# A change to a kernel

A Trainium2 kernel in Tile. Each change is traced through the code before it is run; then its result is given, and at the end why.

## The inputs

From the reference program:

~~~python
D_MODEL = 1024
BATCH = 1
SEQ = 512
DEPTH = 1
HEAD_DIM = 64
RWKV_HEADS = 8
ATTN_HEADS = 8
RWKV_WIDTH = RWKV_HEADS * HEAD_DIM
ATTN_WIDTH = ATTN_HEADS * HEAD_DIM
D_MIX = RWKV_WIDTH + ATTN_WIDTH
DECAY_RANK = 64
ICLR_RANK = 64
MOBA_BLOCK = 256
MOBA_TOPK = 3
Q_CHUNK = 32
RMS_EPS = 1e-6
GN_EPS = 64e-5
NEG = -1e30
N_RWKV_COLS = 3 * RWKV_WIDTH + DECAY_RANK + ICLR_RANK
N_ATTN_COLS = 3 * ATTN_WIDTH
D_IN_PROJ = N_RWKV_COLS + N_ATTN_COLS + D_MIX
RWKV_SPLITS = (RWKV_WIDTH, 2 * RWKV_WIDTH, 3 * RWKV_WIDTH, 3 * RWKV_WIDTH + DECAY_RANK)
kernel_name = "hymba_rwkv7_moba_alibi_sandwich"
_drawn_inputs = setup_inputs
def setup_inputs(seed: int = 0) -> dict:
    key = jax.random.key(seed)
    ks = jax.random.split(key, 16)
    L, D = DEPTH, D_MODEL
    nrm = jax.random.normal
    return {
        "x": nrm(ks[0], (BATCH, SEQ, D), jnp.float32),
        "g_pre": 1.0 + 0.05 * nrm(ks[1], (L, D), jnp.float32),
        "w_in": nrm(ks[2], (L, D, D_IN_PROJ), jnp.float32) * D ** -0.5,
        "tshift_mu": jax.random.uniform(ks[3], (L, N_RWKV_COLS), jnp.float32),
        "w0": jax.random.uniform(ks[4], (L, RWKV_WIDTH), jnp.float32, -6.0, 1.0),
        "w2": nrm(ks[5], (L, DECAY_RANK, RWKV_WIDTH), jnp.float32) * 0.5 * DECAY_RANK ** -0.5,
        "a0": 0.1 * nrm(ks[6], (L, RWKV_WIDTH), jnp.float32),
        "a2": nrm(ks[7], (L, ICLR_RANK, RWKV_WIDTH), jnp.float32) * 0.5 * ICLR_RANK ** -0.5,
        "k_k": 0.85 + 0.05 * nrm(ks[8], (L, RWKV_WIDTH), jnp.float32),
        "k_a": 1.0 + 0.05 * nrm(ks[9], (L, RWKV_WIDTH), jnp.float32),
        "r_k": 0.1 * nrm(ks[10], (L, RWKV_HEADS, HEAD_DIM), jnp.float32),
        "lnx_w": 1.0 + 0.05 * nrm(ks[11], (L, RWKV_WIDTH), jnp.float32),
        "lnx_b": 0.02 * nrm(ks[12], (L, RWKV_WIDTH), jnp.float32),
        "w_out": nrm(ks[13], (L, D_MIX, D), jnp.float32) * D_MIX ** -0.5,
        "g_post": 1.0 + 0.05 * nrm(ks[14], (L, D), jnp.float32),
    }
def setup_inputs(seed=0):
    import zlib
    import numpy as np
    out = dict(_drawn_inputs(seed))
    spreads = {}
    factors = {'w2': 3.408, 'lnx_b': 4.393}
    for name, (base, spread) in spreads.items():
        noise = np.random.default_rng([zlib.crc32(name.encode()), seed]).standard_normal(out[name].shape)
        drawn = base * np.exp(spread * noise) if base else spread * noise
        out[name] = __import__('jax').numpy.asarray(drawn.astype(out[name].dtype))
    for name, factor in factors.items():
        out[name] = (out[name] * factor).astype(out[name].dtype)
    return out
~~~

## The kernel

This version passes the check below.

~~~python
import math
from contextlib import ExitStack, nullcontext
import concourse.bass as bass
import concourse.tile as tile
from concourse import mybir
from concourse.masks import make_identity
from concourse._compat import with_exitstack
F32 = mybir.dt.float32
F32R = mybir.dt.float32r
I32 = mybir.dt.int32
AF = mybir.ActivationFunctionType
ALU = mybir.AluOpType
AX = mybir.AxisListType
PSUM = bass.MemoryType.PSUM
DRAM = bass.MemoryType.DRAM
T = 512
D = 1024
HD = 64
C = 64
NCH = T // C
NP = 4
NH = 8
KT = D // 128
NB = T // 128
RMS_EPS = 1e-6
GN_EPS = 64e-5
NEG = -1e30
HALF_DECAY = 0.5 * math.exp(-0.5)
MU, W0, A0, KK, KA, LNW, LNB, RK, GP = 0, 13, 17, 21, 25, 29, 33, 37, 41
NPRM = 49
T_BUFS, AT_BUFS = 7, 3
PS = {"p": 2, "s": 3, "c": 2, "r": 1}
WARM = 9
PLAN = "k1 r1 k2 r2 k3 r3 v1 v2 v3 V q0 c0 G4 G5 q1 c1 G6 G7 q2 c2 G0 G1 q3 c3 G2 G3"
MM = 232.0
@with_exitstack
def hybrid_layer(ctx, tc, x, xt, params, ranks, w_in, w_v, w_out, g_post, out):
    nc = tc.nc
    cst = ctx.enter_context(tc.tile_pool(name="cst", bufs=1))
    big = ctx.enter_context(tc.tile_pool(name="big", bufs=1))
    wp = ctx.enter_context(tc.tile_pool(name="wp", bufs=3))
    tp = ctx.enter_context(tc.tile_pool(name="tp", bufs=1))
    sm = ctx.enter_context(tc.tile_pool(name="sm", bufs=2))
    dr = ctx.enter_context(tc.tile_pool(name="dr", bufs=1, space=DRAM))
    pm = ctx.enter_context(tc.tile_pool(name="pm", bufs=2, space=PSUM))
    taken = {}
    def kept(pool, dims, dt, tag, name, bufs):
        t = pool.tile([128, *dims], dt, tag=tag, name=name, bufs=bufs)
        taken.setdefault((id(pool), tag), []).append(t.tensor.name)
        return t
    def slot(tag, *dims, dt=F32):
        return big.tile([128, *dims], dt, tag=tag, name=f"{tag}_{'r' if dt is F32R else 'f'}")
    def ring(tag, bufs, *dims, dt=F32):
        return kept(tp, dims, dt, tag, tag, bufs)
    def t2(*dims):
        return ring("t", T_BUFS, *(dims or (T,)))
    def at(*dims):
        return ring("at", AT_BUFS, *(dims or (T,)))
    def mps(tag="c"):
        return kept(pm, (512,), F32, tag, "ps_" + tag, PS[tag])
    def small(name, *shape, bufs=2):
        return sm.tile([128, *shape], F32, name=name, tag=name, bufs=bufs)
    def acp(out, in_, scale=1.0):
        nc.scalar.activation(out, in_, AF.Copy, scale=scale)
    def vcp(out, in_):
        nc.vector.tensor_copy(out, in_)
    def flat(m):
        return m.rearrange("p a b -> p (a b)")
    def mm(*args, **kw):
        return tc.keep_in_program_order(nc.tensor.matmul(*args, **kw))
    def tr(out, in_):
        return tc.keep_in_program_order(nc.tensor.transpose(out, in_, ident))
    clock, flows = [0.0], []
    def begin(gen):
        ns, wait = next(gen)
        clock[0] += ns
        flows.append([clock[0] + wait, gen])
    def side(limit):
        n = 0
        for f in list(flows):
            while n < limit and f in flows and f[0] <= clock[0]:
                try:
                    ns, wait = next(f[1])
                except StopIteration:
                    flows.remove(f)
                    break
                clock[0] += ns
                f[0] = clock[0] + wait
                n += ns > 0
    def stream(gen, limit=3):
        for ns in gen:
            clock[0] += ns
            side(limit)
    def drain(done=lambda: not flows):
        while not done():
            clock[0] = max(clock[0], min(f[0] for f in flows))
            side(1)
    def load_w(src):
        raw = wp.tile([128, 512], F32, tag="wraw", name="wraw")
        nc.sync.dma_start(raw, src)
        return raw
    xr = [slot(n, 4, T) for n in ("AR1", "BT1")]
    prm = cst.tile([128, NPRM], F32, name="prm")
    nc.sync.dma_start(prm, params)
    wr = [slot(n, 4, T) for n in ("BT0", "BQ")]
    wh, wl = ([slot(f"Am{i + j}", 4, T, dt=F32R) for j in (0, 2)] for i in range(2))
    def load_v(k):
        raw = wp.tile([128, 512], F32, tag="wraw", name="wraw")
        nc.sync.dma_start(raw.rearrange("p (i c) -> p i c", i=2),
                          w_v[:, k // 2, :, 256 * (k % 2):256 * (k % 2) + 256].rearrange("i p c -> p i c"))
        return raw
    def load_x(k):
        nc.sync.dma_start(xr[k // 4][:, k % 4, :], xt[128 * k:128 * k + 128, :])
    def load_first(j, g, c0=0, c1=512):
        for i, n in enumerate(((12, 4), (0, 8))[j]):
            nc.sync.dma_start(wr[j][:, 2 * g + i, c0:c1], w_in[n, :, 512 * g + c0:512 * g + c1])
    load_x(0)
    load_first(0, 0, 0, 128)
    load_x(1)
    load_first(0, 0, 128, 512)
    load_x(2)
    load_x(3)
    load_first(0, 1)
    for k in range(4, KT):
        load_x(k)
    for g in range(2):
        load_first(1, g)
    keep = cst.tile([128, 2 * NCH, 32], mybir.dt.bfloat16, name="keep")
    nc.vector.memset(keep, 1.0)
    nc.vector.memset(keep[:, :, 0:1], 0.0)
    ps = mps()
    for _ in range(WARM):
        mm(ps, flat(keep[:, 0:4]), flat(keep), start=True, stop=True)
    cols = cst.tile([128, 4], F32, name="cols")
    eps = cols[:, 0:1]
    for i, v in enumerate((RMS_EPS, -HALF_DECAY, 0.5, -0.5)):
        nc.vector.memset(cols[:, i:i + 1], v)
    warm = cst.tile([128, 1], F32, name="warm")
    nc.scalar.activation(warm, eps, AF.Sqrt)
    ident = cst.tile([128, 128], F32, name="ident")
    make_identity(nc, ident)
    ones = cst.tile([128, 1], F32, name="ones")
    nc.vector.memset(ones, 1.0)
    bones = t2(128)
    nc.vector.memset(bones, 0.0)
    nc.vector.memset(bones[0:64, 0:64], 1.0)
    nc.vector.memset(bones[64:128, 64:128], 1.0)
    bones_r = cst.tile([128, 128], F32R, name="bones_r")
    nc.vector.tensor_copy(bones_r, bones)
    ends = cst.tile([128, 2], F32, name="ends")
    nc.vector.tensor_copy(ends, bones[:, 0:128:64])
    mask = cst.tile([128, 2, C], mybir.dt.bfloat16, name="mask")
    nc.vector.memset(mask, 1.0)
    for g in range(2):
        for i, op in enumerate((ALU.is_gt, ALU.is_ge)):
            blk = mask[64 * g:64 * g + 64, i, :]
            nc.gpsimd.affine_select(out=blk, in_=blk, pattern=[[1, C]], compare_op=op,
                                    fill=0.0, base=0, channel_multiplier=-1)
    dist = cst.tile([128, 10, 128], mybir.dt.bfloat16, name="dist")
    alibi = cst.tile([128, NH, NB], F32, name="alibi")
    tri = cst.tile([128, 2, 128], mybir.dt.bfloat16, name="tri")
    def attn_constants():
        for b in range(NB):
            o = b * (b + 1) // 2
            nc.gpsimd.iota(dist[:, o:o + b + 1, :], pattern=[[128, b + 1], [1, 128]], base=-256,
                           channel_multiplier=0, allow_small_or_imprecise_dtypes=True)
            nc.gpsimd.affine_select(out=dist[:, o + b, :], in_=dist[:, o + b, :], pattern=[[-1, 128]],
                                    compare_op=ALU.is_ge, fill=256.0 * NEG, base=0, channel_multiplier=1)
        nc.gpsimd.iota(alibi[:, 0, :], pattern=[[128, NB]], base=-256, channel_multiplier=1,
                       allow_small_or_imprecise_dtypes=True)
        for h in range(NH - 1, -1, -1):
            nc.vector.tensor_scalar(alibi[:, h, :], alibi[:, 0, :], 2.0 ** -(h + 1), None, ALU.mult)
        nc.vector.tensor_copy(tri[:, 0, :], ident)
        nc.gpsimd.memset(tri[:, 1, :], NEG)
        nc.gpsimd.affine_select(out=tri[:, 1, :], in_=tri[:, 1, :], pattern=[[-1, 128]], compare_op=ALU.is_gt,
                                fill=0.0, base=0, channel_multiplier=1)
    attn_constants()
    def col(i):
        return prm[:, i:i + 1]
    def halves(raw, eng):
        hi = wp.tile([128, 512], F32R, tag="whi", name="whi")
        lo = wp.tile([128, 512], F32R, tag="wlo", name="wlo")
        acp(hi, raw)
        eng.tensor_sub(lo, raw, hi.bitcast(F32))
        return hi, lo
    parts, todo = {}, []
    def weights(n):
        for m in range(n, min(n + 3, len(todo))):
            if m not in parts:
                src, eng = todo[m]
                parts[m] = halves(load_v(src[1]) if isinstance(src, tuple) else load_w(src), eng)
        return parts[n]
    def product(ps, ws, g, q):
        w, h = ((ws[0], xhi), (ws[1], xhi), (ws[0], xlo))[q]
        for k in range(4):
            mm(ps, w[:, k * 128:(k + 1) * 128], h[4 * g + k], start=(g + q + k == 0), stop=(g == 1 and q == 2 and k == 3))
    xhi_t, xlo_t = slot("xhi", KT, T, dt=F32R), slot("xlo", KT, T, dt=F32R)
    xhi, xlo = [xhi_t[:, k, :] for k in range(KT)], [xlo_t[:, k, :] for k in range(KT)]
    def split_first(j, g, c0=0, c1=512):
        for i in range(2):
            m = 2 * g + i
            acp(wh[j][:, m, c0:c1], wr[j][:, m, c0:c1])
            nc.vector.tensor_sub(wl[j][:, m, c0:c1], wr[j][:, m, c0:c1], wh[j][:, m, c0:c1].bitcast(F32))
    for k in range(KT):
        xk = xr[k // 4][:, k % 4, :]
        if k == 0:
            split_first(0, 0, 0, 128)
        if k == 1:
            split_first(0, 0, 128, 512)
        if k == 4:
            split_first(0, 1)
        nc.scalar.activation(xhi[k], xk, AF.Copy, scale=col(GP + k))
        nc.vector.scalar_tensor_tensor(xlo[k], xk, col(GP + k), xhi[k].bitcast(F32), ALU.mult, ALU.subtract)
    for g in range(2):
        split_first(1, g)
    first = [mps(t) for t in "ppss"]
    def first_two(j, k0=0, k1=KT):
        for k in range(k0, k1):
            for i in range(2):
                m, cs = 2 * (k // 4) + i, slice(k % 4 * 128, k % 4 * 128 + 128)
                for n, (w, h) in enumerate(((wh[j], xhi), (wl[j], xhi), (wh[j], xlo))):
                    mm(first[2 * j + i], w[:, m, cs], h[k], start=(k == 0 and n == 0), stop=(k == KT - 1 and n == 2))
    first_two(0)
    sums = None
    for k in range(KT):
        xk = xr[k // 4][:, k % 4, :]
        sq = t2()
        if k == 0:
            nc.gpsimd.tensor_mul(sq, xk, xk)
        else:
            nc.scalar.activation(sq, xk, AF.Square)
        if k:
            nc.vector.tensor_add(sums, sums, sq)
        else:
            sums = sq
    first_two(1, 0, 2)
    omm = cst.tile([128, 13], F32, name="omm")
    nc.vector.tensor_scalar(omm, prm[:, MU:MU + 13], -1.0, 1.0, ALU.mult, ALU.add)
    hprm = cst.tile([128, 16], F32, name="hprm")
    nc.vector.tensor_scalar(hprm[:, 0:8], prm[:, W0:W0 + 8], 0.5, None, ALU.mult)
    nc.vector.tensor_scalar(hprm[:, 8:12], prm[:, KA:KA + 4], 0.5, None, ALU.mult)
    nc.vector.tensor_scalar(hprm[:, 12:16], prm[:, KA:KA + 4], -0.5, 1.0, ALU.mult, ALU.add)
    ps = mps()
    for b in range(NB):
        mm(ps[:, b:b + 1], sums[:, 128 * b:128 * b + 128], ones, start=True, stop=True)
    ss = small("ss", NB, bufs=1)
    nc.scalar.activation(ss, ps[:, 0:NB], AF.Sqrt, scale=1.0 / D, bias=eps)
    nc.vector.reciprocal(ss, ss)
    rn = t2(NB, 128)
    nc.vector.tensor_copy(rn, ss.unsqueeze(2).to_broadcast([128, NB, 128]))
    first_two(1, 2, 5)
    ps = mps()
    for b in range(NB):
        tr(ps[:, 128 * b:128 * b + 128], rn[:, b, :])
    rinv = cst.tile([128, T], F32, name="rinv")
    acp(rinv, ps)
    def shifted(ps, m):
        t, q = t2(), t2()
        nc.vector.tensor_mul(q, ps, rinv)
        acp(t, q, scale=omm[:, m:m + 1])
        nc.vector.scalar_tensor_tensor(t[:, 1:T], q[:, 0:T - 1], col(MU + m), t[:, 1:T], ALU.mult, ALU.add)
        return t
    def rsqrt(y, x):
        nc.gpsimd.tensor_tensor(y, x, cols[:, 3:4].to_broadcast(list(x.shape)), ALU.pow)
    lw = slot("V", 4, T, dt=F32R)
    la = [ring("qx", 2, T, dt=F32R) for _ in range(2)]
    def ranks_in():
        for i in range(2):
            raw = load_w(ranks[i])
            acp(lw[:, i, :], raw)
            nc.vector.tensor_sub(lw[:, 2 + i, :], raw, lw[:, i, :].bitcast(F32))
    ranks_in()
    first_two(1, 5)
    lt = shifted(first[0], 12)
    nc.scalar.activation(lt[0:64, :], lt[0:64, :], AF.Tanh)
    for i in range(2):
        src = lt[64 * i:64 * i + 64, :]
        acp(la[i][0:64, :], src)
        nc.vector.tensor_sub(la[i][64:128, :], src, la[i][0:64, :].bitcast(F32))
    dec = cst.tile([128, NCH, NP], F32, name="dec")
    bonus = [cst.tile([128, T], F32, name=f"bonus{p}") for p in range(NP)]
    AR, BT = [slot(f"AR{g}", 2, NCH, 2, C) for g in range(2)], [slot(f"BT{g}", 2, NCH, 128) for g in range(2)]
    UV = slot("UV", NCH, NH, HD)
    BKs = slot("BK", 2, NCH, 2, C)
    Am = [slot(f"Am{p}", 2, NCH, 2, C) for p in range(NP)]
    keys, bon, paired = [None] * NP, [None] * NP, [None] * NP
    v3 = lambda t: t.rearrange("p (c t) -> p c t", t=C)
    bd = dr.tile([2, NP, 2 * NCH, 32, 32], F32, name="bd")
    qd = dr.tile([2, NP, 2 * NCH, 32, 32], F32, name="qd")
    td = dr.tile([NP, 2 * NCH, 32, 32], F32, name="td")
    def rwkv_keys(p, ps):
        g, q = p // 2, p % 2
        ar = AR[g][:, q]
        k = shifted(ps, 4 + p)
        sq = t2()
        nc.scalar.activation(sq, k, AF.Square, scale=col(KK + p))
        yield 0, 0
        th = []
        for i in range(2):
            ps = mps()
            for hl in range(2):
                mm(ps, lw[:, 2 * hl + i, 128 * p:128 * p + 128], la[i], start=(hl == 0), stop=(hl == 1))
            t = at() if i else t2()
            nc.scalar.activation(t, ps, AF.Tanh, scale=0.5, bias=hprm[:, 4 * i + p:4 * i + p + 1])
            th.append(t)
        thw, tha = th
        nc.scalar.activation(thw, thw, AF.Identity, scale=-HALF_DECAY, bias=cols[:, 1:2])
        L = t2()
        nc.vector.tensor_tensor_scan(L, flat(keep), thw, 0.0, ALU.mult, ALU.add)
        L4 = L.rearrange("p (c h t) -> p c h t", h=2, t=32)
        hl = small("hl", NCH, 1)
        nc.vector.tensor_copy(hl, L4[:, :, 0, 31:32])
        nc.vector.tensor_tensor(L4[:, :, 0, :], L4[:, :, 0, :], hl.to_broadcast([128, NCH, 32]), ALU.subtract)
        dl = small("dl", NCH, 1)
        nc.vector.tensor_add(dl[:, 0:NCH - 1], L4[:, 0:NCH - 1, 1, 31:32], hl[:, 1:NCH])
        nc.scalar.activation(dec[:, 0:NCH - 1, p:p + 1], dl[:, 0:NCH - 1], AF.Exp)
        E = ring("E", 2, NCH, C + 1)
        nc.scalar.activation(E[:, :, 0:1], hl, AF.Exp, scale=-1.0)
        nc.scalar.activation(E[:, :, 1:C + 1], L.rearrange("p (c t) -> p c t", t=C), AF.Exp)
        en = at()
        nc.scalar.activation(en, L, AF.Exp, scale=-1.0)
        yield 4 * MM, 2500
        ps = mps()
        for b in range(NB):
            mm(ps[:, 2 * b:2 * b + 2], sq[:, 128 * b:128 * b + 128], ends, start=True, stop=True)
        n2 = small("n2", 2, 2 * NB)
        nc.vector.tensor_scalar(n2[:, 0, :], ps[:, 0:2 * NB], 1e-24, None, ALU.max)
        rsqrt(n2[:, 1, :], n2[:, 0, :])
        rn = t2(2 * NB, HD)
        acp(rn, n2[:, 1, :].unsqueeze(2).to_broadcast([128, 2 * NB, HD]))
        yield 900, 2500
        ps = mps()
        for b in range(NB):
            tr(ps[:, 128 * b:128 * b + 128], flat(rn[:, 2 * b:2 * b + 2, :]))
        kkn = at()
        nc.vector.scalar_tensor_tensor(kkn, k, col(KK + p), ps, ALU.mult, ALU.mult)
        BK = BKs[:, q]
        nc.vector.scalar_tensor_tensor(ar[:, :, 0, :], v3(kkn), -1.0, E[:, :, 0:C], ALU.mult, ALU.mult)
        nc.vector.tensor_mul(kkn, kkn, en)
        gk = t2()
        nc.scalar.activation(gk, tha, AF.Identity, scale=hprm[:, 8 + p:9 + p], bias=hprm[:, 12 + p:13 + p])
        nc.vector.tensor_mul(k, k, gk)
        nc.scalar.activation(tha, tha, AF.Identity, scale=0.5, bias=cols[:, 2:3])
        while p > 1 and not paired[p - 2]:
            yield 0, 300
        nc.vector.tensor_mul(BK[:, :, 0, :], v3(kkn), v3(tha))
        nc.vector.tensor_mul(BK[:, :, 1, :], v3(k), v3(en))
        keys[p] = k, E
        yield 900, 0
    def rwkv_pairs(p, ps):
        g, q = p // 2, p % 2
        r = shifted(ps, p)
        yield 0, 0
        while keys[p] is None:
            yield 0, 300
        (k, E), BK = keys[p], BKs[:, q]
        ar, bt, am = AR[g][:, q], BT[g][:, q], Am[p]
        nc.vector.tensor_mul(ar[:, :, 1, :], v3(r), E[:, :, 1:C + 1])
        yield 0, 4000
        msk = flat(mask).unsqueeze(1).to_broadcast([128, 4, 128])
        for c0 in (0, 4):
            ps = mps("r")
            for c in range(4):
                tr(ps[:, 128 * c:128 * c + 128], flat(BK[:, c0 + c]))
            acp(bt[:, c0:c0 + 4, :], ps.rearrange("p (c n) -> p c n", c=4))
            yield 900, 0
            pe = [mps("s") for _ in range(2)]
            for c in range(4):
                for e in range(2):
                    h = slice(64 * e, 64 * e + 64)
                    mm(pe[e][:, 128 * c:128 * c + 128], flat(BK[h, c0 + c]), flat(ar[h, c0 + c]), start=True, stop=True)
            for e in range(2):
                nc.vector.tensor_mul(am[:, e, c0:c0 + 4].rearrange("p c a b -> p c (a b)"),
                                     pe[e].rearrange("p (c n) -> p c n", c=4), msk)
            if c0:
                for hf in range(2):
                    d = slice(32 * hf, 32 * hf + 32)
                    nc.sync.dma_start(bd[hf, p].rearrange("n s t -> s n t"),
                                      am[d, :, :, 0, d].rearrange("s e c t -> s (e c) t"))
                paired[p] = True
            yield 1800, 1000
        nc.vector.scalar_tensor_tensor(r, r, col(RK + p), k, ALU.mult, ALU.mult)
        rk = [ring("kx", 2, T, dt=F32R) for _ in range(2)]
        acp(rk[0], r)
        nc.vector.tensor_sub(rk[1], r, rk[0].bitcast(F32))
        yield 0, 1500
        ps = mps("r")
        for i in range(2):
            mm(ps, bones_r, rk[i], start=(i == 0), stop=(i == 1))
        acp(bonus[p], ps)
        bon[p] = True
        yield 2 * MM, 0
    def rwkv_values(p, ps):
        v = shifted(ps, 8 + p)
        yield 0, 3000
        ps = mps()
        for b in range(NB):
            tr(ps[:, 128 * b:128 * b + 128], v[:, 128 * b:128 * b + 128])
        pv = ps.rearrange("p (b n) -> p b n", b=NB)
        for s in range(2):
            acp(UV[64:128, s:NCH:2, 2 * p:2 * p + 2, :].rearrange("p b e i -> p b (e i)"), pv[64 * s:64 * s + 64])
        while not bon[p]:
            yield 900, 300
        nc.vector.tensor_mul(bonus[p], bonus[p], v)
        yield 900, 0
    ready = {}
    def rwkv_inverse():
        while not all(paired):
            yield 0, 300
        bq = slot("BQ", 2, 1024)
        B, Q = (bq[:, i, :].rearrange("n (s t) -> n s t", t=32) for i in range(2))
        for p in range(NP):
            for hf in range(2):
                n = 64 * hf + 16 * p
                nc.sync.dma_start(bq[n:n + 16, 0, :], bd[hf, p].rearrange("n s t -> n (s t)"))
        yield 0, 4500
        tm = t2()
        nc.vector.tensor_copy(Q, B)
        nc.vector.memset(bq[:, 1, 0:1024:33], 1.0)
        for u in range(1, 31):
            w = 31 - u
            t = tm[:, 0:u * w].rearrange("n (s t) -> n s t", t=w)
            nc.vector.tensor_mul(t, Q[:, 0:u, u:u + 1].to_broadcast([128, u, w]),
                                 B[:, u:u + 1, u + 1:32].to_broadcast([128, u, w]))
            nc.vector.tensor_add(Q[:, 0:u, u + 1:32], Q[:, 0:u, u + 1:32], t)
            yield 0, 800
        nc.sync.dma_start(qd.rearrange("h p n s t -> (h p n) (s t)"), bq[:, 1, :])
        nc.vector.tensor_copy(B[0:64], Q[0:64].rearrange("n s t -> n t s"))
        nc.sync.dma_start(td.rearrange("p n s t -> (p n) (s t)"), bq[0:64, 0, :])
        xq = slot("BK", 2048)[0:64].rearrange("s (p e c t) -> s p e c t", p=NP, e=2, t=32)
        nc.sync.dma_start(xq[0:32].rearrange("s p e c t -> s (p e c) t"), td.rearrange("p n s t -> s (p n) t"))
        for p in range(NP):
            for hf in range(2):
                d = slice(32 * hf, 32 * hf + 32)
                nc.sync.dma_start(Am[p][d, :, :, 0, d].rearrange("s e c t -> s (e c) t"),
                                  qd[hf, p].rearrange("n s t -> s n t"))
        yield 0, 7000
        for g in range(2):
            px = mps().rearrange("s (q c t) -> s q c t", q=2, t=32)
            for q in range(2):
                for c in range(NCH):
                    for e in range(2):
                        mm(px[64 * e + 32:64 * e + 64, q, c, :], Am[2 * g + q][0:32, e, c, 0, 32:64],
                           xq[0:32, 2 * g + q, e, c, :], start=True, stop=True)
            for e in range(2):
                (acp, vcp)[e](xq[32:64, 2 * g:2 * g + 2, e], px[64 * e + 32:64 * e + 64])
        yield 2600, 500
        for g in range(2):
            px = mps().rearrange("s (q c t) -> s q c t", q=2, t=32)
            for q in range(2):
                for c in range(NCH):
                    for e in range(2):
                        mm(px[64 * e:64 * e + 32, q, c, :], xq[32:64, 2 * g + q, e, c, :],
                           Am[2 * g + q][32:64, e, c, 0, 32:64], start=True, stop=True)
            for q in range(2):
                for e in range(2):
                    (acp, vcp)[e](Am[2 * g + q][0:32, e, :, 0, 32:64], px[64 * e:64 * e + 32, q])
        ready["inverse"] = True
        yield 2600, 800
    heads = [(h, h // 2, h % 2) for h in range(NH)]
    yt = [None]
    def rwkv_chain():
        while not ready.get("inverse"):
            yield 0, 500
        yt[0] = slot("BK", NB, NH, HD)
        rows = lambda i: slice(64 * i, 64 * i + 64)
        lo, hi = rows(0), rows(1)
        def values_in(c):
            ry = [mps("ss"[e] if c % 2 == 0 else "sr"[e])[:, 0:NP * HD].rearrange("p (q i) -> p q i", i=HD) for e in range(2)]
            for s in (1, 0):
                for h, p, e in heads:
                    mm(ry[e][rows(s), p, :], Am[p][hi, e, c, s, :], UV[hi, c, h, :], start=(p == 0), stop=False,
                       skip_group_check=True)
            return ry
        ry = values_in(0)
        yield 1200, 0
        P = None
        for c in range(NCH):
            uv, last = UV[:, c], c == NCH - 1
            if c:
                for s in (1, 0):
                    for h, p, e in heads:
                        mm(ry[e][rows(s), p, :], AR[p // 2][rows(e), p % 2, c, s, :], P[rows(e), p, :], start=False,
                           stop=(s == 0 and p == NP - 1), skip_group_check=True)
            acp(uv[lo, 0:8:2], ry[0][lo])
            vcp(uv[lo, 1:8:2], ry[1][lo])
            if not last:
                d = mps()[:, 0:NP * HD].rearrange("p (q i) -> p q i", i=HD)
                for h, p, e in heads:
                    mm(d[rows(e), p, :], BT[p // 2][hi, p % 2, c, rows(e)], UV[hi, c, h, :], start=(p == 0), stop=False,
                       skip_group_check=True)
            yield 1200 * (c > 0) + 600, 400
            u = mps()[:, 0:NP * HD].rearrange("p (q i) -> p q i", i=HD)
            for h, p, e in heads:
                mm(u[rows(e), p, :], Am[p][lo, e, c, 0, :], uv[lo, h, :], start=True, stop=True)
            acp(uv[lo, 0:8:2], u[lo])
            vcp(uv[lo, 1:8:2], u[hi])
            if not last:
                rn = values_in(c + 1)
            yield 600 + 1200 * (not last), 100
            if not last:
                for h, p, e in heads:
                    mm(d[rows(e), p, :], BT[p // 2][lo, p % 2, c, rows(e)], uv[lo, h, :], start=False,
                       stop=(p == NP - 1), skip_group_check=True)
                Pn = ring("E", 2, NCH * (C + 1))[:, 0:NP * HD].rearrange("p (q i) -> p q i", i=HD)
                if c:
                    nc.vector.tensor_add(Pn, d, P)
                nc.vector.tensor_mul(Pn, Pn if c else d, dec[:, c, :].unsqueeze(2).to_broadcast([128, NP, HD]))
                P = Pn
            for h, p, e in heads:
                mm(ry[e][hi, p, :], Am[p][lo, e, c, 1, :], uv[lo, h, :], start=False, stop=(p == NP - 1),
                   skip_group_check=True)
            for e in range(2):
                acp(yt[0][rows(c % 2), c // 2, e:8:2], ry[e][hi])
            ry = None if last else rn
            yield 1200, 700
        ready["chain"] = True
        yield from rwkv_norm()
    def rwkv_norm():
        y = yt[0].rearrange("p b h i -> p (b h) i")
        s, mean = small("gn", 2, 32, bufs=1), small("mean", 32, bufs=1)
        for i in range(4):
            hs = slice(8 * i, 8 * i + 8)
            nc.vector.tensor_reduce(mean[:, hs], y[:, hs], AX.X, ALU.add)
            nc.vector.tensor_scalar(mean[:, hs], mean[:, hs], 1.0 / HD, None, ALU.mult)
            nc.vector.tensor_sub(y[:, hs], y[:, hs], mean[:, hs].unsqueeze(2).to_broadcast([128, 8, HD]))
            sq = t2(8, HD)
            nc.scalar.activation(sq, y[:, hs], AF.Square)
            nc.vector.tensor_reduce(s[:, 0, hs], sq, AX.X, ALU.add)
            nc.vector.tensor_scalar(s[:, 0, hs], s[:, 0, hs], 1.0 / HD, GN_EPS, ALU.mult, ALU.add)
            rsqrt(s[:, 1, hs], s[:, 0, hs])
            yield 0, 3000
            nc.vector.tensor_mul(y[:, hs], y[:, hs], s[:, 1, hs].unsqueeze(2).to_broadcast([128, 8, HD]))
        yield 0, 3000
        for p in range(NP):
            ps = mps("r")
            for b in range(NB):
                tr(ps[:, 128 * b:128 * b + 128], flat(yt[0][:, b, 2 * p:2 * p + 2, :]))
            yn = t2()
            nc.scalar.activation(yn, ps, AF.Identity, scale=col(LNW + p), bias=col(LNB + p))
            nc.vector.tensor_add(bonus[p], yn, bonus[p])
            yield 900, 2500
        ready["out"] = True
    V = [None]
    def attn_v(loads):
        V[0] = slot("V", NB, NH, 66)
        nc.gpsimd.memset(V[0][:, :, :, 64:65], 1.0)
        ps = [mps(t) for t in "sssr"]
        for k in range(KT):
            hi, lo = weights(loads + k)
            for j, (w, h) in enumerate(((hi, xhi), (lo, xhi), (hi, xlo))):
                for b in range(NB):
                    mm(ps[b], h[k][:, 128 * b:128 * b + 128], w, start=(k + j == 0), stop=(k == KT - 1 and j == 2))
                yield 4 * MM
        for b in range(NB):
            acp(V[0][:, b, :, 0:64], ps[b].rearrange("p (h d) -> p h d", d=HD), scale=ss[:, b:b + 1])
    qk, later = [None] * NP, {}
    def attn_q(p, ps):
        if p in (0, 3):
            u = slot("BQ", 4, T, dt=F32R)
        else:
            if p == 1:
                later["UV"] = slot("UV", 8, T, dt=F32R)
            u = later["UV"][:, 4 * p - 4:4 * p, :]
        qb, kb = [u[:, 0, :], u[:, 1, :]], [u[:, 2, :], u[:, 3, :]]
        if p % 2:
            t = slot("BT0", 4, T, dt=F32R)
            qx, kx = [t[:, 0, :], t[:, 1, :]], [t[:, 2, :], t[:, 3, :]]
        else:
            qx = [ring("qx", 2, T, dt=F32R) for _ in range(2)]
            kx = [ring("kx", 2, T, dt=F32R) for _ in range(2)]
        qk[p] = qx, kx, qb, kb
        q = t2()
        nc.vector.tensor_mul(q, ps, rinv)
        for e in range(2):
            nc.gpsimd.memset(qb[e][64:65, :].bitcast(F32), 0.0)
            nc.gpsimd.memset(kb[e][64:65, :].bitcast(F32), 1.0)
            hh, ll = slice(64 * e, 64 * e + 64), slice(64 - 64 * e, 128 - 64 * e)
            sc = 0.125 * 2.0 ** (2 * p + e + 1)
            acp(qx[e][hh, :], q[hh, :], scale=sc)
            nc.vector.scalar_tensor_tensor(qx[e][ll, :], q[hh, :], sc, qx[e][hh, :].bitcast(F32), ALU.mult, ALU.subtract)
            acp(qb[e][0:64, :], q[hh, :], scale=sc)
    def attn_k(p, ps):
        qx, kx, qb, kb = qk[p]
        k = t2()
        nc.vector.tensor_mul(k, ps, rinv)
        for e in range(2):
            hh, ll = slice(64 * e, 64 * e + 64), slice(64 - 64 * e, 128 - 64 * e)
            acp(kx[e][hh, :], k[hh, :])
            nc.vector.tensor_sub(kb[e][0:64, :], k[hh, :], kx[e][hh, :].bitcast(F32))
            acp(kx[e][ll, :], kx[e][hh, :].bitcast(F32))
        begin(attn_pair(p))
    yhi, ylo = [None] * 2, [None] * 2
    def attn_pair(p):
        qx, kx, qb, kb = qk[p]
        while not ready.get("chain"):
            yield 0, 500
        if p == 0:
            t = slot("BT1", 4, T, dt=F32R)
            yhi[1] = [t[:, i, :] for i in range(4)]
        yield 0, 2000
        m = small("mx", 2, NB)
        for e in range(2):
            for b in range(NB):
                n, ts = (b + 1) * 128, slice(128 * b, 128 * b + 128)
                ps = mps("s")
                mm(ps[:, 0:n], qx[e][:, ts], kx[e][:, 0:n], start=True, stop=False)
                mm(ps[:, 0:n], qb[e][0:65, ts], kb[e][0:65, 0:n], start=False, stop=True)
                i = b * (b + 1) // 2
                nc.vector.tensor_tensor_reduce(at()[:, 0:n], ps[:, 0:n], dist[:, i:i + b + 1, :].rearrange("p j s -> p (j s)"),
                                               -1.0, 3.0e38, ALU.add, ALU.min, m[:, e, b:b + 1])
                if b % 2:
                    yield (350, 800)[b // 2], 600
        for e in range(2):
            ps = mps("r")
            for b in range(NB):
                tr(ps[0:1, 128 * b:128 * b + 128], m[:, e, b:b + 1])
            acp(qb[e][64:65, :], ps[0:1, :])
            yield 250, 100
        yn = t2(NB, 2, HD)
        for e in range(2):
            h = 2 * p + e
            po = mps()[:, 0:NB * 66].rearrange("p (b n) -> p b n", n=66)
            PT = [None] * NB
            def times_values(j):
                for b in range(j, NB):
                    mm(po[:, b, 0:65], PT[j][:, 128 * (b - j):128 * (b - j) + 128], V[0][:, j, h, 0:65],
                       start=(j == 0 and b == 0), stop=(j == b), skip_group_check=True)
            for j in range(NB):
                n, cs = T - 128 * j, slice(128 * j, 128 * j + 128)
                ps = mps("s")
                mm(ps[:, 0:n], kx[e][:, cs], qx[e][:, 128 * j:T], start=True, stop=False)
                mm(ps[:, 0:n], kb[e][0:65, cs], qb[e][0:65, 128 * j:T], start=False, stop=False)
                mm(ps[:, 0:128], tri[:, 0, :], tri[:, 1, :], start=False, stop=True)
                PT[j] = t2()
                nc.scalar.activation(PT[j][:, 0:n], ps[:, 0:n], AF.Exp, scale=2.0 ** -(h + 1), bias=alibi[:, h, j:j + 1])
                yield 2 * MM * n / T + 80, 0
                if j:
                    times_values(j - 1)
                    yield 220 * (NB - j + 1), 0
            yield 0, 600
            times_values(NB - 1)
            rs = small("rs", NB)
            nc.vector.reciprocal(rs, po[:, :, 64])
            nc.vector.tensor_mul(yn[:, :, e, :], po[:, :, 0:64], rs.unsqueeze(2).to_broadcast([128, NB, HD]))
            yield 220, 0
        while ("G", p + 4) not in ready or (p == 0 and not ready.get("out")):
            yield 0, 500
        yield 0, 1500
        if ylo[1] is None:
            t = slot("BK", 4, T, dt=F32R)
            ylo[1] = [t[:, i, :] for i in range(4)]
        ps = mps("r")
        for b in range(NB):
            tr(ps[:, 128 * b:128 * b + 128], flat(yn[:, b]))
        gated(NP + p, ps)
        ready["attn"] = p
        yield 900, 0
    gate = [None] * 8
    def gates(i, ps):
        if i == 4:
            later["G"] = slot("yt0", 2, T)
        if i in (4, 5):
            t = later["G"][:, i - 4, :]
        else:
            n = (i - 6) % 8
            if n % 4 == 0:
                later["AR"] = slot(f"AR{n // 4}", 4, T)
            t = later["AR"][:, n % 4, :]
        gate[i] = t
        q = t2()
        nc.vector.tensor_mul(q, ps, rinv)
        nc.scalar.activation(t, q, AF.Tanh, scale=0.5)
        nc.vector.scalar_tensor_tensor(t, t, 1.0, q, ALU.add, ALU.mult)
        ready["G", i] = True
    def gated(i, src):
        y = at()
        nc.vector.scalar_tensor_tensor(y, src, 0.5, gate[i], ALU.mult, ALU.mult)
        acp(yhi[i // 4][i % 4], y)
        nc.vector.tensor_sub(ylo[i // 4][i % 4], y, yhi[i // 4][i % 4].bitcast(F32))
    who, wlo = [None] * 4, [None] * 4
    def wout(k):
        if who[k // 2] is None:
            who[k // 2] = slot(f"Am{(k // 2 + 2) % 4}", 2, 1024, dt=F32R)
            if k > 3:
                if "WL" not in later:
                    later["WL"] = slot("UV", 2, 2, 1024, dt=F32R)
                wlo[k // 2] = later["WL"][:, k // 2 - 2]
            else:
                wlo[k // 2] = slot(("BQ", "BT0")[k // 2], 2, 1024, dt=F32R)
        for n in range(2):
            cs = slice(512 * n, 512 * n + 512)
            raw = load_w(w_out[0, 128 * k:128 * k + 128, cs])
            hi, lo = who[k // 2][:, k % 2, cs], wlo[k // 2][:, k % 2, cs]
            acp(hi, raw)
            (nc.gpsimd, nc.vector)[n].tensor_sub(lo, raw, hi.bitcast(F32))
    def out_weights():
        while ready.get("attn", -1) < 2:
            yield 0, 500
        for k in range(4, 8):
            wout(k)
            yield 0, 2500
        while ready.get("attn", -1) < 3:
            yield 0, 500
        for k in range(4):
            wout(k)
            yield 0, 2500
    col0 = {"k": 512, "r": 0, "v": 1024, "q": 1664, "c": 2176, "G": 3200}
    take = {"k": lambda p, ps: begin(rwkv_keys(p, ps)), "r": lambda p, ps: begin(rwkv_pairs(p, ps)),
            "v": lambda p, ps: begin(rwkv_values(p, ps)), "q": attn_q, "c": attn_k, "G": gates}
    order = PLAN.split()
    base = []
    for name in order:
        base.append(len(todo))
        if name == "V":
            todo.extend((("V", k), nc.gpsimd) for k in range(KT))
        else:
            c0 = col0[name[0]] + 128 * int(name[1])
            todo.extend((w_in[c0 // 128, :, 512 * g:512 * g + 512], nc.gpsimd) for g in range(2))
    def projections():
        for name, n in zip(order, base):
            if name == "V":
                drain(lambda: all(paired) and all(bon))
                yield from attn_v(n)
                continue
            ps = mps("p")
            for g in range(2):
                ws = weights(n + g)
                for q in range(3):
                    product(ps, ws, g, q)
                    yield 4 * MM
            take[name[0]](int(name[1]), ps)
            if name == "r3":
                begin(rwkv_inverse())
                begin(rwkv_chain())
                begin(out_weights())
    begin(rwkv_keys(0, first[1]))
    begin(rwkv_pairs(0, first[2]))
    begin(rwkv_values(0, first[3]))
    stream(projections())
    drain(lambda: ready.get("attn", -1) == 3 and ready.get("out"))
    for ys, tag in ((yhi, "xhi"), (ylo, "xlo")):
        t = slot(tag, KT, T, dt=F32R)
        ys[0] = [t[:, i, :] for i in range(4)]
    for p in range(NP):
        gated(p, bonus[p])
    drain()
    gpb = slot("yt0", 1024)
    nc.sync.dma_start(gpb, g_post.to_broadcast([128, 1024]))
    xb = x[0].rearrange("(b p) d -> p b d", p=128)
    pieces = [(b, c) for b in range(NB) for c in ((0, 512), (512, 1024))][:-1] + [(NB - 1, (512, 768)), (NB - 1, (768, 1024))]
    acc = [None] * len(pieces)
    def half(i, g):
        b, cs = pieces[i][0], slice(*pieces[i][1])
        if g:
            acc[i] = mps("spcspcspc"[i])[:, 0:cs.stop - cs.start]
        n = 0
        for y, ws in ((yhi, who), (ylo, who), (yhi, wlo)):
            for k in range(4 * g, 4 * g + 4):
                mm(acc[i], y[g][k % 4][:, 128 * b:128 * b + 128], ws[k // 2][:, k % 2, cs], start=(g == 1 and n == 0),
                   stop=(g == 0 and n == 11))
                n += 1
    half(0, 1)
    half(1, 1)
    n = 0
    for b in range(NB):
        st = small("st", 5)
        mine = [i for i in range(len(pieces)) if pieces[i][0] == b]
        xs = [load_w(xb[:, b, 512 * n:512 * n + 512]) for n in range(2)]
        os = [at() for _ in range(2)]
        for j, i in enumerate(mine):
            if i + 2 < len(pieces):
                half(i + 2, 1)
            half(i, 0)
            cs = slice(*pieces[i][1])
            w, ps = cs.stop - cs.start, acc[i]
            sq = t2()
            nc.scalar.activation(sq[:, 0:w], ps, AF.Square, accum_out=st[:, j:j + 1])
            if j == len(mine) - 1:
                nc.vector.tensor_reduce(st[:, 3:4], st[:, 0:len(mine)], AX.X, ALU.add)
            nc.vector.tensor_mul(os[cs.start // 512][:, cs.start % 512:cs.start % 512 + w], ps, gpb[:, cs])
        nc.scalar.activation(st[:, 3:4], st[:, 3:4], AF.Sqrt, scale=1.0 / D, bias=eps)
        nc.vector.reciprocal(st[:, 3:4], st[:, 3:4])
        for i in mine:
            cs = slice(*pieces[i][1])
            n, ls = cs.start // 512, slice(cs.start % 512, cs.start % 512 + cs.stop - cs.start)
            nc.vector.scalar_tensor_tensor(os[n][:, ls], os[n][:, ls], st[:, 3:4], xs[n][:, ls], ALU.mult, ALU.add)
            nc.sync.dma_start(out[0, 128 * b:128 * b + 128, cs], os[n][:, ls])
    writer = {}
    for ins in nc.cur_bb.bb.instructions:
        for o in getattr(ins, "outs", ()):
            ap = getattr(o, "bass_ap", None)
            if ap is not None:
                writer.setdefault(ap.tensor.name, ins)
    order = {n: i for i, n in enumerate(writer)}
    for names in taken.values():
        names = sorted(names, key=order.get)
        for a, b in zip(names, names[1:]):
            tc.add_manual_dep(writer[b], writer[a].name,
                              mybir.DependencyInfo(mybir.DependencyClass.NoSync, mybir.DependencyReason.DATA),
                              reason="buffers in order")
_INS = ['x', 'xt', 'params', 'ranks', 'w_in', 'w_v', 'w_out', 'g_post']
_OUTS = [((1, 512, 1024), 'float32')]
def laid_out(x, g_pre, w_in, tshift_mu, w0, w2, a0, a2, k_k, k_a, r_k, lnx_w, lnx_b, **rest):
    import numpy as np
    vectors = [tshift_mu, w0, a0, k_k, k_a, lnx_w, lnx_b, r_k, g_pre]
    w = np.asarray(w_in)[0].reshape(KT, 128, -1, 128)
    wv = np.asarray(w_in)[0, :, 2688:3200].reshape(4, 2, 128, 2, 256)
    w2, a2 = np.asarray(w2)[0], np.asarray(a2)[0]
    return dict(rest, x=x,
                xt=np.asarray(x)[0].T,
                params=np.concatenate([np.asarray(v).reshape(-1, 128) for v in vectors]).T,
                ranks=np.stack([np.concatenate([w2, w2]), np.concatenate([a2, a2])]),
                w_in=w.transpose(2, 1, 0, 3).reshape(-1, 128, D),
                w_v=wv.transpose(3, 0, 2, 1, 4).reshape(2, 4, 128, 512))
def kernel(**inputs):
    import numpy as _np
    import concourse.bacc as _bacc
    import concourse.tile as _tile
    from concourse import mybir as _mybir
    from concourse.bass_utils import run_bass_kernel_spmd as _run
    nc = _bacc.Bacc("TRN2", target_bir_lowering=False, num_devices=1)
    inputs = laid_out(**inputs)
    arrays, args = {}, []
    for name in _INS:
        a = _np.ascontiguousarray(inputs[name])
        arrays[f"in_{name}_dram"] = a
        args.append(nc.dram_tensor(f"in_{name}_dram", a.shape, _mybir.dt.from_np(a.dtype), kind="ExternalInput").ap())
    for i, (shape, dtype) in enumerate(_OUTS):
        dt = _mybir.dt.from_np(_np.dtype(dtype))
        args.append(nc.dram_tensor(f"out_{i}_dram", shape, dt, kind="ExternalOutput").ap())
    with _tile.TileContext(nc) as tc:
        hybrid_layer(tc, *args)
    r = _run(nc, [arrays], core_ids=[0])
    got = tuple(r.results[0][f"out_{i}_dram"] for i in range(len(_OUTS)))
    return got[0]
~~~

## The check

Each version is built for the chip and then run in the instruction-level simulator with its race detector on. The run must end, and the outputs must be finite and agree with the reference within bounds. A version can fail by a data race, a semaphore race, a deadlock, NaN or inf, wrong values, a read of memory that it has not written, or a refusal by the build. The simulator fills memory that was never written with NaN and refuses most reads of bytes that still belong to an earlier tile. Tile gives a tile its slot at its first write; tiles of one tag take their slots in the order in which the code first writes them, while other ready work may be reordered; a deadlock over slots is found when the kernel is built. The race detector takes semaphore waits and drains, with what follows from them, as order. Queue order serves between TensorE's matmuls and transposes, except in the row-tile case below; on another engine it does not order a compute instruction's write after an earlier compute instruction's read, whatever the distance. It also counts as data races, when nothing orders them, two engines on one PSUM bank and 32-partition quadrant, reads included; two matmuls from different row tiles of one tiling mode into one bank and quadrant; and two Pool instructions in which different Q7 cores both read or both write the same 16 partitions, the cores being counted from each operand's start partition. A wait on an engine's compute instruction covers its earlier compute instructions. Most reads of SBUF or PSUM bytes last written under another tensor's name are refused, padding included.

## Change 1, to the kernel above

~~~diff
--- before.py
+++ after.py
@@ -233,7 +233,7 @@
             nc.vector.tensor_add(sums, sums, sq)
         else:
             sums = sq
-    first_two(1, 0, 2)
+    first_two(1, 0, 4)
     omm = cst.tile([128, 13], F32, name="omm")
     nc.vector.tensor_scalar(omm, prm[:, MU:MU + 13], -1.0, 1.0, ALU.mult, ALU.add)
     hprm = cst.tile([128, 16], F32, name="hprm")
@@ -248,7 +248,7 @@
     nc.vector.reciprocal(ss, ss)
     rn = t2(NB, 128)
     nc.vector.tensor_copy(rn, ss.unsqueeze(2).to_broadcast([128, NB, 128]))
-    first_two(1, 2, 5)
+    first_two(1, 4, 6)
     ps = mps()
     for b in range(NB):
         tr(ps[:, 128 * b:128 * b + 128], rn[:, b, :])
@@ -269,8 +269,8 @@
             raw = load_w(ranks[i])
             acp(lw[:, i, :], raw)
             nc.vector.tensor_sub(lw[:, 2 + i, :], raw, lw[:, i, :].bitcast(F32))
+    first_two(1, 6)
     ranks_in()
-    first_two(1, 5)
     lt = shifted(first[0], 12)
     nc.scalar.activation(lt[0:64, :], lt[0:64, :], AF.Tanh)
     for i in range(2):
@@ -280,10 +280,10 @@
     dec = cst.tile([128, NCH, NP], F32, name="dec")
     bonus = [cst.tile([128, T], F32, name=f"bonus{p}") for p in range(NP)]
     AR, BT = [slot(f"AR{g}", 2, NCH, 2, C) for g in range(2)], [slot(f"BT{g}", 2, NCH, 128) for g in range(2)]
-    UV = slot("UV", NCH, NH, HD)
+    UV = slot("UV", NCH, 2, NP, HD)
     BKs = slot("BK", 2, NCH, 2, C)
     Am = [slot(f"Am{p}", 2, NCH, 2, C) for p in range(NP)]
-    keys, bon, paired = [None] * NP, [None] * NP, [None] * NP
+    keys, bon, paired, since = [None] * NP, [None] * NP, [None] * NP, [None] * NP
     v3 = lambda t: t.rearrange("p (c t) -> p c t", t=C)
     bd = dr.tile([2, NP, 2 * NCH, 32, 32], F32, name="bd")
     qd = dr.tile([2, NP, 2 * NCH, 32, 32], F32, name="qd")
@@ -319,7 +319,7 @@
         nc.scalar.activation(E[:, :, 1:C + 1], L.rearrange("p (c t) -> p c t", t=C), AF.Exp)
         en = at()
         nc.scalar.activation(en, L, AF.Exp, scale=-1.0)
-        yield 4 * MM, 2500
+        yield 4 * MM, 4000
         ps = mps()
         for b in range(NB):
             mm(ps[:, 2 * b:2 * b + 2], sq[:, 128 * b:128 * b + 128], ends, start=True, stop=True)
@@ -328,7 +328,7 @@
         rsqrt(n2[:, 1, :], n2[:, 0, :])
         rn = t2(2 * NB, HD)
         acp(rn, n2[:, 1, :].unsqueeze(2).to_broadcast([128, 2 * NB, HD]))
-        yield 900, 2500
+        yield 900, 4500
         ps = mps()
         for b in range(NB):
             tr(ps[:, 128 * b:128 * b + 128], flat(rn[:, 2 * b:2 * b + 2, :]))
@@ -346,6 +346,7 @@
         nc.vector.tensor_mul(BK[:, :, 0, :], v3(kkn), v3(tha))
         nc.vector.tensor_mul(BK[:, :, 1, :], v3(k), v3(en))
         keys[p] = k, E
+        since[p] = clock[0]
         yield 900, 0
     def rwkv_pairs(p, ps):
         g, q = p // 2, p % 2
@@ -356,7 +357,7 @@
         (k, E), BK = keys[p], BKs[:, q]
         ar, bt, am = AR[g][:, q], BT[g][:, q], Am[p]
         nc.vector.tensor_mul(ar[:, :, 1, :], v3(r), E[:, :, 1:C + 1])
-        yield 0, 4000
+        yield 0, max(4000, since[p] + 9000 - clock[0])
         msk = flat(mask).unsqueeze(1).to_broadcast([128, 4, 128])
         for c0 in (0, 4):
             ps = mps("r")
@@ -392,13 +393,13 @@
         yield 2 * MM, 0
     def rwkv_values(p, ps):
         v = shifted(ps, 8 + p)
-        yield 0, 3000
+        yield 0, 5000
         ps = mps()
         for b in range(NB):
             tr(ps[:, 128 * b:128 * b + 128], v[:, 128 * b:128 * b + 128])
         pv = ps.rearrange("p (b n) -> p b n", b=NB)
         for s in range(2):
-            acp(UV[64:128, s:NCH:2, 2 * p:2 * p + 2, :].rearrange("p b e i -> p b (e i)"), pv[64 * s:64 * s + 64])
+            acp(UV[64:128, s:NCH:2, :, p, :], pv[64 * s:64 * s + 64].rearrange("p b (e i) -> p b e i", e=2))
         while not bon[p]:
             yield 900, 300
         nc.vector.tensor_mul(bonus[p], bonus[p], v)
@@ -467,40 +468,40 @@
         lo, hi = rows(0), rows(1)
         def values_in(c):
             ry = [mps("ss"[e] if c % 2 == 0 else "sr"[e])[:, 0:NP * HD].rearrange("p (q i) -> p q i", i=HD) for e in range(2)]
-            for s in (1, 0):
-                for h, p, e in heads:
-                    mm(ry[e][rows(s), p, :], Am[p][hi, e, c, s, :], UV[hi, c, h, :], start=(p == 0), stop=False,
+            for p in range(NP):
+                for e, s in ((0, 0), (1, 0), (1, 1), (0, 1)):
+                    mm(ry[e][rows(s ^ e), p, :], Am[p][hi, e, c, s, :], UV[hi, c, e, p, :], start=(p == 0), stop=False,
                        skip_group_check=True)
             return ry
         ry = values_in(0)
-        yield 1200, 0
+        yield 1000, 500
         P = None
         for c in range(NCH):
             uv, last = UV[:, c], c == NCH - 1
             if c:
-                for s in (1, 0):
-                    for h, p, e in heads:
-                        mm(ry[e][rows(s), p, :], AR[p // 2][rows(e), p % 2, c, s, :], P[rows(e), p, :], start=False,
+                for p in range(NP):
+                    for e, s in ((0, 0), (1, 0), (0, 1), (1, 1)):
+                        mm(ry[e][rows(s ^ e), p, :], AR[p // 2][rows(e), p % 2, c, s, :], P[rows(e), p, :], start=False,
                            stop=(s == 0 and p == NP - 1), skip_group_check=True)
-            acp(uv[lo, 0:8:2], ry[0][lo])
-            vcp(uv[lo, 1:8:2], ry[1][lo])
+            acp(uv[lo, 0], ry[0][lo])
+            vcp(uv[lo, 1], ry[1][hi])
             if not last:
                 d = mps()[:, 0:NP * HD].rearrange("p (q i) -> p q i", i=HD)
                 for h, p, e in heads:
-                    mm(d[rows(e), p, :], BT[p // 2][hi, p % 2, c, rows(e)], UV[hi, c, h, :], start=(p == 0), stop=False,
+                    mm(d[rows(e), p, :], BT[p // 2][hi, p % 2, c, rows(e)], uv[hi, e, p, :], start=(p == 0), stop=False,
                        skip_group_check=True)
-            yield 1200 * (c > 0) + 600, 400
+            yield 900 * (c > 0) + 500, 600
             u = mps()[:, 0:NP * HD].rearrange("p (q i) -> p q i", i=HD)
             for h, p, e in heads:
-                mm(u[rows(e), p, :], Am[p][lo, e, c, 0, :], uv[lo, h, :], start=True, stop=True)
-            acp(uv[lo, 0:8:2], u[lo])
-            vcp(uv[lo, 1:8:2], u[hi])
+                mm(u[rows(e), p, :], Am[p][lo, e, c, 0, :], uv[lo, e, p, :], start=True, stop=True)
+            acp(uv[lo, 0], u[lo])
+            vcp(uv[lo, 1], u[hi])
             if not last:
                 rn = values_in(c + 1)
-            yield 600 + 1200 * (not last), 100
+            yield 500 + 1000 * (not last), 100
             if not last:
                 for h, p, e in heads:
-                    mm(d[rows(e), p, :], BT[p // 2][lo, p % 2, c, rows(e)], uv[lo, h, :], start=False,
+                    mm(d[rows(e), p, :], BT[p // 2][lo, p % 2, c, rows(e)], uv[lo, e, p, :], start=False,
                        stop=(p == NP - 1), skip_group_check=True)
                 Pn = ring("E", 2, NCH * (C + 1))[:, 0:NP * HD].rearrange("p (q i) -> p q i", i=HD)
                 if c:
@@ -508,12 +509,12 @@
                 nc.vector.tensor_mul(Pn, Pn if c else d, dec[:, c, :].unsqueeze(2).to_broadcast([128, NP, HD]))
                 P = Pn
             for h, p, e in heads:
-                mm(ry[e][hi, p, :], Am[p][lo, e, c, 1, :], uv[lo, h, :], start=False, stop=(p == NP - 1),
+                mm(ry[e][rows(1 - e), p, :], Am[p][lo, e, c, 1, :], uv[lo, e, p, :], start=False, stop=(p == NP - 1),
                    skip_group_check=True)
             for e in range(2):
-                acp(yt[0][rows(c % 2), c // 2, e:8:2], ry[e][hi])
+                acp(yt[0][rows(c % 2), c // 2, e:8:2], ry[e][rows(1 - e)])
             ry = None if last else rn
-            yield 1200, 700
+            yield 1000, 900
         ready["chain"] = True
         yield from rwkv_norm()
     def rwkv_norm():
~~~

### Trace

1. The hunks, in order.
- `first_two(1, 0, 4)`, `first_two(1, 4, 6)` and `first_two(1, 6)` redistribute eight k-steps into `first[2]` and `first[3]` (tag `s`). `ranks_in()` moves after the last of them.
- `UV` becomes `[128, NCH, 2, NP, HD]`; a list `since` is added.
- `rwkv_keys` yields wait 4000 and 4500 in place of 2500 and 2500, and `since[p] = clock[0]` is set at its end.
- `rwkv_pairs` waits `max(4000, since[p] + 9000 - clock[0])`.
- `rwkv_values` waits 5000 in place of 3000, and its copy writes `UV[64:128, s:NCH:2, :, p, :]`.
- `rwkv_chain`: bank `ry[e]` now holds output s in `rows(s ^ e)`, the loops over p, e and s are reordered, UV is indexed `[c, e, p]`, and the yields change.

2. `first_two`: k = 0-3, 4-5, 6-7 covers each k once. `start=(k == 0 and n == 0)` is met in the first call and `stop` at k = 7 in the last. `ranks_in` writes `lw` and has no PSUM operand, and its first readers are in `rwkv_keys` step 2, later in the code. This closes.

3. `UV`: 8 x 2 x 4 x 64 = 4096 fp32 per partition, equal to 8 x 8 x 64 before, so the slot keeps its size. The source `pv[64 * s:64 * s + 64]` is [64, 4, 128], split to [64, 4, 2, 64]; the destination has the same dims. Column e·64 + i is head 2p + e, so `UV[hi, c, e, p]` is the old `UV[hi, c, h]`. No stale index remains in the chain: `uv[lo, 0]` is [64, 4, 64] and so is `ry[0][lo]`.

4. Does the swapped half in `ry[1]` break accumulation? For e = 1, s = 0 goes to rows 64-127 and s = 1 to rows 0-63. The read `vcp(uv[lo, 1], ry[1][hi])` takes s = 0; the final matmul and copy use `rows(1 - e)`, which is s = 1 for both e. With p = 0, each of the four (e, s) pairs starts once in its own bank and pair of quadrants. The Trainium skill's PSUM page says that a first matmul clears bits over the bank and only the quadrants it writes, so p = 1, 2, 3 overwrite cleared columns and later matmuls add. Values are right.

5. Do different row tiles meet unordered in a `ry` bank? `values_in(c)` uses row tile 64. The AR matmuls use row tile 64·e and read `P`, which waits on the `d` matmuls issued after `values_in(c)`; that wait covers the earlier ones. The final matmuls use row tile 0 and read `uv[lo]`, written after the `u` matmuls, which follow the AR ones. The new s order inside AR is therefore covered too. This closes.

6. Now the waits. They feed `clock` and so decide the order in which the generators write their code. Tag `at` has `AT_BUFS` = 3. In `rwkv_keys`, step 2 allocates `tha` (`t = at() if i else t2()`) and `en = at()`; both are last read in step 4, after `kkn = at()`. One flow alone needs exactly three. Question: can `rwkv_keys(1)` run step 2 before `rwkv_keys(0)` runs step 4?

7. The clock by hand, with `4 * MM` = 928. The `begin` calls leave keys0 due at 0, pairs0 at 0, values0 at 5000.
- Slice 1 of k1: clock 928. keys0 step 2 runs: clock 1856, due 1856 + 4000 = 5856. pairs0 polls.
- Slices 2, 3, 4: 2784, 3712, 4640; only pairs0 polls, at cost 0.
- Slice 5: 5568. keys0 (5856) is not due. values0 runs its transposes, finds `bon[0]` unset and yields 900, 300: clock 6468, due 6768.
- Slice 6: 7396. keys0 step 3: clock 8296, due 8296 + 4500 = 12796. values0 polls for 900: clock 9196, due 9496.

8. The product of k1 is complete, so `take["k"]` calls `begin(rwkv_keys(1, ps))`: first step, `yield 0, 0`, due 9196. The first slice of r1 then makes the clock 10124. In `side`, keys0 (12796) is not due; values0 polls, clock 11024; keys1 (9196) is due and n is 1, under the limit 3. It runs step 2, allocating `tha1` and `en1`. keys0 step 4 has not been emitted.

9. The first writes of tag `at` are therefore emitted as tha0, en0, tha1, en1, and only later kkn0. Slots: tha0, en0 and tha1 take all three; en1 needs a release.
- tha0 is released after `nc.vector.tensor_mul(BK[:, :, 0, :], v3(kkn), v3(tha))`, which needs kkn0.
- en0 is released after `nc.vector.tensor_mul(kkn, kkn, en)`, which needs kkn0.
- tha1 is released after step 4 of keys1, which needs kkn1, later still.
- kkn0 may be first written only after en1, by tag order and by the closing loop's `tc.add_manual_dep(writer[b], writer[a].name, ...)`.
So en1 waits for kkn0's readers and kkn0 waits for en1: a cycle.

10. Is the cycle already in the old timing? With waits of 2500 and values0 at 3000: keys0 step 2 leaves the clock at 1856, due 4356. Slice 3 is 3712 and values0 makes it 4612. Slice 4 is 5540: keys0 step 3, clock 6440, due 8940; values0 makes it 7340. Slice 5 is 8268, then 9168 with values0. Slice 6 is 10096, and keys0 step 4 is due and runs before k1's `begin`. The order was tha0, en0, kkn0, tha1, with never more than three live. The longer waits alone create the overlap.

11. Remaining places, briefly. `since[0]` is set beside `keys[0]` with no yield between them, so `rwkv_pairs` never reads None. The inverse still takes over 24000 ns of scan waits alone, longer than `attn_v`'s 24 x 928 = 22272, so the chain's `s` banks are not requested while `attn_v` holds three of them.

12. Weighing: the chain's new layout, the row tiles and the UV shape close. The slot cycle on `at` between en1 and kkn0 follows from fixed emission order, so no scheduling avoids it, and it is met when the kernel is built, before any value exists. The forecast is a deadlock over slots.

Verdict before the run: it deadlocks (chance of passing: 4 in 100).

### Result

The version deadlocked.

~~~text
DeadlockException: Deadlock detected!
Tile V_f_1243 (needed by I-1244, InstMemset from kernel.py::548) is waiting for a slot of tag 'V' of pool 'big' (bufs=1); all of that tag's slots are held by V_r_347.
Tile UV_r_2297 (needed by I-2301, InstMemset from kernel.py::577) is waiting for a slot of tag 'UV' of pool 'big' (bufs=1); all of that tag's slots are held by UV_f_389.
Tile t_618 (needed by I-619, InstTensorTensor from kernel.py::259) is waiting for a slot of tag 't' (without tag= or offset=, a tile's tag is its name) of pool 'tp' (bufs=7); all of that tag's slots are held by t_398, t_405, t_410, t_505, t_534, t_560, t_579.
Tile at_545 (needed by I-546, InstActivation from kernel.py::321) is waiting for a slot of tag 'at' (without tag= or offset=, a tile's tag is its name) of pool 'tp' (bufs=3); all of that tag's slots are held by at_446, at_460, at_531.
Tile whi_689 (needed by I-691, InstActivation from kernel.py::64) is waiting for a slot of tag 'whi' (without tag= or offset=, a tile's tag is its name) of pool 'wp' (bufs=3); all of that tag's slots are held by whi_515, whi_583, whi_625.
Tile wraw_847 (needed by I-848, InstDMACopy from kernel.py::100) is waiting for a slot of tag 'wraw' (without tag= or offset=, a tile's tag is its name) of pool 'wp' (bufs=3); all of that tag's slots are held by wraw_687, wraw_713, wraw_783.
If the tiles on a line above must be live at the same time, raise bufs= for their tag or give some of them another tag.
  line 833, in kernel: with _tile.TileContext(nc) as tc:
~~~

## Trying a fix

Step 9 found it: at_545 is en1, and the holders at_446, at_460 and at_531 are tha0, en0 and tha1. The longer key waits set it off. A repair must keep `rwkv_keys(p)` off `at` until `keys[p - 1]` is set, leaving the waits.

~~~diff
--- before.py
+++ after.py
@@ -296,4 +296,6 @@
         nc.scalar.activation(sq, k, AF.Square, scale=col(KK + p))
         yield 0, 0
+        while p and keys[p - 1] is None:
+            yield 0, 300
         th = []
         for i in range(2):
~~~

Each head now takes its three `at` tiles after the previous head's last use. Counted with the new clock, keys1 step 2 runs just after keys0 step 4, with k0, r0, v0, k1, sq1, thw and L live: exactly the seven `t` slots. The fourth pairing slips, but about 26 inverse scan steps still follow the start of `attn_v`, which has 24 slices. The `t` count and a late chain are the remaining risks. Chance of passing: 83 in 100.

The patched version passed the check.

The pass confirms that the guard removes the slot cycle, though the patched version was not run on a chip. It cures the fault and keeps both longer key waits. It gives up the overlap of neighbouring heads' later key parts. "A repair must keep `rwkv_keys(p)` off `at`" is too strong: by the same clock, waits of 2500 in `rwkv_keys` would also put step 4 of `rwkv_keys(0)` before step 2 of `rwkv_keys(1)`. That version was not run. The chain's new layout was tested only together with the rest.

## Why change 1 failed

Tiles of one tag are first written in code order, and a slot is freed only after its tile's last reader. Together these decide the case. The check's text gives the order, the messages show the three slots held, and `tc.add_manual_dep` in the closing loop records the same order. The kernel before the change had the same three `at()` calls, and no guard: only its waits of 2500 let `rwkv_keys(0)` finish before head 1's flow began.

On a chip. The build stops while the instructions are being ordered, so no program exists and nothing reaches a chip.

The trace in hindsight. The forecast was right. Step 9 decided it, on the clock of steps 7 and 8; 12796, 9196 and 11024 recount correctly.

Step 9 misplaces one release: "en0 is released after `nc.vector.tensor_mul(kkn, kkn, en)`". The last reader is `nc.vector.tensor_mul(BK[:, :, 1, :], v3(k), v3(en))`. The cycle stands, since the quoted read still needs kkn0.

Step 2 puts the first readers of `lw` in `rwkv_keys`. `ranks_in` itself reads `lw[:, i, :]` in its `tensor_sub`, which changes nothing in the step's conclusion.

Step 11 says "over 24000 ns of scan waits alone". The loop `range(1, 31)` gives 30 waits of 800, exactly 24000, and the comparison with 22272 ignores when the inverse starts relative to `attn_v`.

The pass of the patched version, which keeps these chain lines, settles in the simulator the doubts of steps 3 to 5.

To carry over. When a change alters the waits between generator steps that allocate from one ordered ring, replay the clock and list the first writes of each tag: a later head's tile emitted before an earlier head's last one can close a slot cycle.
